# A change to a kernel

A Trainium2 kernel in raw Bass. Each change is traced through the code before it is run; then its result is given, and at the end why.

## The inputs

From the reference program:

~~~python
D_MODEL = 1024
BATCH = 1
SEQ = 512
DEPTH = 2
CHUNK = 64
Q_BLOCK = 128
MIX_WIDTH = D_MODEL
FOX_HEADS = 8
FOX_HEAD_DIM = 64
FOX_WIDTH = FOX_HEADS * FOX_HEAD_DIM
RET_HEADS = 4
RET_HEAD_DIM = 128
RET_WIDTH = RET_HEADS * RET_HEAD_DIM
IN_WIDTH = 3 * FOX_WIDTH + FOX_HEADS + 4 * RET_WIDTH
ROPE_BASE = 10000.0
N_GROUPS = 4
EXPERTS_PER_GROUP = 8
N_EXPERTS = N_GROUPS * EXPERTS_PER_GROUP
TOP_K_INNER = 2
D_EXPERT = D_MODEL // 2
DISPATCH_BLOCK = 128
RMS_EPS = 1e-6
kernel_name = 'hybrid_fox_retnet_hmoe_trunk'
_drawn_inputs = setup_inputs
def setup_inputs(seed: int = 0) -> dict:
    key = jax.random.key(seed)
    ks = jax.random.split(key, 14)
    f32 = jnp.float32
    def nrm(k, shape, scale):
        return jax.random.normal(k, shape, f32) * scale
    return {
        'x': nrm(ks[0], (BATCH, SEQ, D_MODEL), 1.0),
        'norm_mix_w': 1.0 + nrm(ks[1], (DEPTH, D_MODEL), 0.1),
        'w_in': nrm(ks[2], (DEPTH, D_MODEL, IN_WIDTH), D_MODEL ** -0.5),
        'fox_forget_b': jax.random.uniform(ks[3], (DEPTH, FOX_HEADS), f32, 1.0, 3.0),
        'w_out': nrm(ks[4], (DEPTH, MIX_WIDTH, D_MODEL), MIX_WIDTH ** -0.5),
        'norm_ffn_w': 1.0 + nrm(ks[5], (DEPTH, D_MODEL), 0.1),
        'w_router_group': nrm(ks[6], (DEPTH, D_MODEL, N_GROUPS), D_MODEL ** -0.5),
        'b_router_group': nrm(ks[7], (DEPTH, N_GROUPS), 0.01),
        'w_router_expert': nrm(ks[8], (DEPTH, D_MODEL, N_EXPERTS), D_MODEL ** -0.5),
        'b_router_expert': nrm(ks[9], (DEPTH, N_EXPERTS), 0.01),
        'w_expert_gate': nrm(ks[10], (DEPTH, N_EXPERTS, D_MODEL, D_EXPERT), D_MODEL ** -0.5),
        'w_expert_up': nrm(ks[11], (DEPTH, N_EXPERTS, D_MODEL, D_EXPERT), D_MODEL ** -0.5),
        'w_expert_down': nrm(ks[12], (DEPTH, N_EXPERTS, D_EXPERT, D_MODEL), D_EXPERT ** -0.5),
        'norm_final_w': 1.0 + nrm(ks[13], (D_MODEL,), 0.1),
    }
def setup_inputs(seed=0):
    import zlib
    import numpy as np
    out = dict(_drawn_inputs(seed))
    spreads = {}
    factors = {'b_router_group': 3.272}
    for name, (base, spread) in spreads.items():
        noise = np.random.default_rng([zlib.crc32(name.encode()), seed]).standard_normal(out[name].shape)
        drawn = base * np.exp(spread * noise) if base else spread * noise
        out[name] = __import__('jax').numpy.asarray(drawn.astype(out[name].dtype))
    for name, factor in factors.items():
        out[name] = (out[name] * factor).astype(out[name].dtype)
    return out
~~~

## The kernel

This version passes the check below. Parts that the changes do not touch are left out, as marked.

~~~python
import numpy as np
import concourse.bass as bass
from concourse import mybir
from contextlib import ExitStack
F32 = mybir.dt.float32
F32R = mybir.dt.float32r
I16 = mybir.dt.int16
I32 = mybir.dt.int32
ALU = mybir.AluOpType
ACT = mybir.ActivationFunctionType
AX = mybir.AxisListType
P = 128
DEPTH, T, D = 2, 512, 1024
NT = T // P
KC = D // P
FH, FD = 8, 64
RH, RD = 4, 128
CHUNK = 64
NG, EPG, TOPK = 4, 8, 2
NE = NG * EPG
DE = D // 2
EPS = 1e-6
ROPE_BASE = 10000.0
NEG = -3.0e38
SLOTS = 64
N_SMALL = 6 * DEPTH + 2 * (DEPTH - 1)
MAXBLK = T // SLOTS
NOV = max(k for k in range(NE * MAXBLK)
          if min(k, NE) * (SLOTS + 1) + max(k - NE, 0) * SLOTS <= T * TOPK)
NMORE = NOV + NOV % 2
NCOL = NE + NMORE
EMPTY = 2 * T
assert T & (T - 1) == 0
EXPERT = 2 * KC * DE + (DE // P) * D
RING = 3
TAIL = NE % RING or RING
SLAB = KC * P
HT0 = 0
KT0 = HT0 + 2 * KC * T
FV0 = EXPERT
RQ0 = FV0 + NT * 512
RK0 = RQ0 + RH * T
RV0 = RK0 + RH * T
RG0 = RV0 + NT * 512
DK0 = RG0 + RH * T
RAW, CUT = 2, 3
WR0 = 2 * EXPERT
WS0 = WR0 + RAW * SLAB
FP = FH // 2
QT0 = 3 * EXPERT - FH * T
WO0 = WR0
WK0 = RING * EXPERT
MX0 = WK0
PB0 = MX0 + KC * T
PLEN = P * NT * (NT + 1) // 2
PB2, PB3 = KT0 + FP * T, QT0 + FP * T
CA0 = PB2 + PLEN
PT0 = PB0 + 2 * PLEN
TA0 = PT0 + PLEN
CS0 = TA0 + 2 * T
AREA = CS0 + 2 * T
XN0 = PT0
XG0 = PB0
XT0 = XG0 + 3 * 512
SG0 = XT0 + 512
HH0 = SG0 + 256
HX0 = HH0 + 256
YH0 = HX0 + 256
OH0 = YH0 + 4 * 512
assert PLEN <= (RH - 1) * T and OH0 + 2 * T <= AREA and DK0 + RH * T <= 2 * EXPERT and KT0 + FH * T <= EXPERT
assert KC * T <= FH * T and KC * 512 <= KC * T
assert CA0 + T <= EXPERT and PB3 + PLEN <= 3 * EXPERT
assert WS0 + 2 * CUT * SLAB <= QT0 and WO0 + KC * D <= QT0
FN0 = EXPERT
FW0 = WR0
def pblk(qb):
    return P * qb * (qb + 1) // 2
def tblk(j):
    return sum(T - P * i for i in range(j))
def const_layout():
    parts = [("ident", P), ("mask", P), ("ones", P), ("lower", P), ("slot", P),
             ("g", NG), ("o", EPG), ("over", MAXBLK - 1), ("step", MAXBLK - 1), ("blk", NMORE),
             ("row", TOPK * NT), ("off", 1), ("eps", 1), ("one", 1), ("head", FH)]
    at, out = 0, {}
    for name, n in parts:
        out[name] = (at, at + n)
        at += n
    return out, at
CONST, NCONST = const_layout()
def constants():
    p = np.arange(P)
    c = np.zeros((P, NCONST), np.float32)
    def put(name, v):
        c[:, CONST[name][0]:CONST[name][1]] = v
    put("ident", np.eye(P))
    put("mask", np.where(p[:, None] >= p[None, :], 0.0, NEG))
    put("ones", 1.0)
    put("lower", p[:, None] < p[None, :])
    put("slot", p % SLOTS)
    put("g", np.arange(NG) - NG)
    put("o", np.arange(EPG) - EPG)
    put("over", SLOTS * np.arange(1, MAXBLK) + 1)
    put("step", SLOTS * np.arange(1, MAXBLK))
    put("blk", np.arange(NMORE) + 1)
    tok = p[:, None] + P * np.arange(NT)[None]
    put("row", np.concatenate([tok] * TOPK, axis=1) - EMPTY)
    put("off", (EMPTY + T * (p >= SLOTS))[:, None])
    put("eps", EPS)
    put("one", 1.0)
    put("head", p[:, None] % 32 == np.arange(FH)[None])
    half = RD // 2
    inv = (np.float32(1.0) / (np.float32(ROPE_BASE) ** (np.arange(half, dtype=np.float32) / np.float32(half)))).astype(np.float32)
    ang = inv[:, None] * np.arange(T, dtype=np.float32)[None, :]
    cos, sin = np.cos(ang), np.sin(ang)
    cs = np.concatenate([np.concatenate([cos, cos]), np.concatenate([-sin, sin])], axis=1).astype(np.float32)
    lg = np.log(1.0 - 2.0 ** (-5.0 - np.arange(RH)))
    l, j = np.arange(P)[:, None], np.arange(T)[None, :]
    power = np.where(l // CHUNK == j // CHUNK, np.abs(j - l), j - l)
    live = (l // CHUNK) <= (j // CHUNK)
    decay = np.where(live[None], np.exp(lg[:, None, None] * power[None]), 0.0) * RD ** -0.5
    decay = decay.transpose(1, 0, 2).reshape(P, RH * T).astype(np.float32)
    number = np.broadcast_to(np.arange(T), (P, T)).astype(np.int16)
    return {"const": c, "rope": cs, "decay": decay, "number": np.ascontiguousarray(number)}
KINDS = ("fq", "fk", "fv", "rq", "rk", "rv", "rg")
FF_COL = 3 * FH * FD
UNITS = ([("ff",)] + [(kind, i) for kind in ("fv", "rv") for i in range(4)]
         + [(kind, i) for i in range(4) for kind in ("fq", "fk")]
         + [(kind, i) for kind in ("rq", "rk", "rg") for i in range(4)])
COLUMN = {("ff",): FF_COL}
COLUMN.update({(kind, i): 512 * n + (0 if kind in ("fv", "rv") else P * i) + (FH if n >= 3 else 0)
               for n, kind in enumerate(KINDS) for i in range(4)})
NU = len(UNITS)
def steps():
    out = [("normT", c) for c in range(KC)]
    first = 1 + 8 + 4
    out += UNITS[:first]
    for n, unit in enumerate(UNITS[first:]):
        m, j = n // NT, n % NT
        out += [("S", m, j), unit]
        if m:
            out += [("PT", 2 * m - 2, j), ("PT", 2 * m - 1, j)]
            if j:
                out += [("PV", m - 1, j - 1)]
            elif m > 1:
                out += [("PV", m - 2, NT - 1)]
    last = [("PT", FH - 2), ("PT", FH - 1)]
    out += [("RS", 0, 0), ("RS", 0, 1)] + [(*h, 0) for h in last] + [("PV", FP - 2, 3), ("RS", 0, 2)]
    out += [(*h, 1) for h in last] + [("PV", FP - 1, 0)]
    out += [(*h, 2) for h in last] + [("RS", 0, 3), ("PV", FP - 1, 1)]
    out += [(*h, 3) for h in last] + [("RS", 1, 0), ("PV", FP - 1, 2), ("RS", 1, 1), ("PV", FP - 1, 3)]
    out += [("RS", 1, 2), ("RS", 1, 3)]
    leading = [[("mh", 0), ("ws", 0), ("ws", 1)], [("mh", 1), ("mh", 2), ("ws", 2), ("ws", 3)],
               [("mh", 3), ("mh", 4), ("ws", 4), ("ws", 5)], [("mh", 5), ("ws", 6), ("ws", 7)]]
    rest = [[], [("ml", 0)], [("ml", 1), ("ml", 2)], [("ml", 3), ("ml", 4)]]
    for r in range(RH):
        if r and r + 1 < RH:
            out += [("RS", r + 1, j) for j in range(NT)]
        out += rest[r] + [("RV", r)]
        if r:
            out += [("RN", r - 1)]
        out += leading[r]
    for i in range(4):
        for stage in range(3):
            at = out.index(("gate", i, stage - 1) if stage else ("rg", i)) + 2
            while out[at][0] not in ("S", "PT", "RS") or out[at][2] % 2:
                at += 1
            out.insert(at, ("gate", i, stage))
    out += [("begin", 0, 0), ("ml", 5), ("RN", RH - 1), ("mh", 6), ("ml", 6), ("begin", 0, 1), ("mh", 7), ("ml", 7)]
    out += [("wo", 0, 0), ("wo", 0, 1), ("wo", 1, 0), ("wo", 1, 1), ("fT", 0, 0), ("fT", 0, 1),
            ("wo", 2, 0), ("wo", 2, 1), ("lg", 0, 0), ("lg", 0, 1), ("fT", 1, 0), ("fT", 1, 1), ("wo", 3, 0),
            ("fT", 2, 0), ("fT", 2, 1), ("lg", 1, 0), ("lg", 1, 1), ("fT", 3, 0), ("lg", 2, 0), ("lg", 2, 1),
            ("lg", 3, 0), ("wo", 3, 1), ("fT", 3, 1), ("lg", 3, 1), ("rank",), ("table",), ("wtab",)]
    return out
STEPS = steps()
def banks():
    acc, uses, where = 0, [0] * 8, {}
    for s in STEPS + [("more",)]:
        kind = s[0]
        if kind in ("gate", "mh", "ml", "ws"):
            continue
        if kind == "begin":
            s = ("wo", *s[1:])
        if kind in ("S", "fv", "rv"):
            if kind == "S":
                made = [(("S", 2 * s[1] + i, s[2]), 2 + i) for i in range(2)]
            elif s[1] == 0:
                made = [(("v", kind, t), (2, 3, 4, 5)[t] if kind == "fv" else (6, 7, 2, 3)[t]) for t in range(NT)]
            else:
                made = []
            for name, b in made:
                where[name] = (b, uses[b])
                uses[b] += 1
            continue
        if kind == "PT":
            b = 4 + s[1] % 2
        elif kind == "PV":
            s = ("O", s[1])
            b = 6 + s[1] % 2
        elif kind == "normT":
            b = s[1]
        elif kind == "RS":
            b = 2 + (s[2] if s[1] else s[2] % 2)
        elif kind == "RV":
            b = 6 + s[1] % 2
        elif kind == "RN":
            b = 4 + s[1] % 2
        elif kind == "lg":
            s, b = s[:2], 2 + s[1] % 2
        elif kind == "fT":
            b = 4 + (2 * s[1] + s[2]) % 4
        elif kind == "rank":
            b = 5
        elif kind == "table":
            b = 4
        elif kind == "wtab":
            b = 6
        elif kind == "more":
            b = 7
        elif s not in where:
            b = acc % 2
            acc += 1
        if s not in where:
            where[s] = (b, uses[b])
            uses[b] += 1
    return where, uses
WHERE, USES = banks()
def trunk_kernel(nc, x, norm_mix_w, w_in, fox_forget_b, w_out, norm_ffn_w, w_router_group, b_router_group,
                 w_router_expert, b_router_expert, w_expert_gate, w_expert_up, w_expert_down, norm_final_w,
                 const, rope, decay, number, out):
    with ExitStack() as ctx:
        def sb(name, shape, dt=F32):
            return ctx.enter_context(nc.sbuf_tensor(name, shape, dt))
        def sem(name):
            return ctx.enter_context(nc.semaphore(name))
        rows_dram = nc.dram_tensor("rows", [2 * T, 512], F32, kind="Internal").ap()
        area = sb("area", [P, AREA])
        area_base = nc.sbuf_base - 4 * AREA
        xres = sb("xres", [P, NT, D])
        kst = sb("kst", [P, NCONST])
        rtw = sb("rtw", [P, DEPTH, KC, NG + NE])
        rtb = sb("rtb", [P, DEPTH, NG + NE])
        nmw = sb("nmw", [P, DEPTH, KC])
        nfw = sb("nfw", [P, DEPTH, KC])
        nfe = sb("nfe", [P, DEPTH, KC])
        fgb = sb("fgb", [FH, DEPTH])
        stat = sb("stat", [P, 32])
        sums = sb("sums", [P, 2, P], F32R)
        head = sb("head", [P, FH], F32R)
        rowsum = sb("rowsum", [P, 16])
        gath = sb("gath", [P, NCOL], I32)
        slot_tok = sb("slot_tok", [P, NCOL])
        slot_w = sb("slot_w", [P, NCOL])
        gcur = sb("gcur", [P, 1], I32)
        tokn = sb("tokn", [P, T], I16)
        ovn = sb("ovn", [1, 1], I32)
        ove = sb("ove", [1, NOV], I32)
        def k(name):
            return kst[:, CONST[name][0]:CONST[name][1]]
        def at(start, n, parts=P):
            return area[0:parts, start:start + n]
        def split(name, start, shape):
            return nc.alloc_sbuf_tensor_at(name, [P, *shape], F32R, offset=area_base + 4 * start)
        h_hi = split("h_hi", HT0, [KC, T])
        h_lo = split("h_lo", HT0 + KC * T, [KC, T])
        w_hi = [split(f"w_hi{i}", WS0 + 2 * i * SLAB, [KC, P]) for i in range(CUT)]
        w_lo = [split(f"w_lo{i}", WS0 + (2 * i + 1) * SLAB, [KC, P]) for i in range(CUT)]
        qT = at(QT0, FP * T).rearrange("p (m t) -> p m t", m=FP)
        kT = at(KT0, FP * T).rearrange("p (m t) -> p m t", m=FP)
        forget = split("forget", CA0, [T])
        fv = at(FV0, NT * 512).rearrange("p (t n) -> p t n", t=NT)
        rq = at(RQ0, RH * T).rearrange("p (h t) -> p h t", h=RH)
        rk = at(RK0, RH * T).rearrange("p (h t) -> p h t", h=RH)
        rv = at(RV0, NT * 512).rearrange("p (t n) -> p t n", t=NT)
        rg = at(RG0, RH * T).rearrange("p (h t) -> p h t", h=RH)
        dk = at(DK0, RH * T).rearrange("p (h t) -> p h t", h=RH)
        slab = [at(WR0 + i * SLAB, SLAB).rearrange("p (c n) -> p c n", c=KC) for i in range(RAW)]
        mix_hi, mix_lo = split("mix_hi", KT0, [KC, T]), split("mix_lo", MX0, [KC, T])
        wo_hi = [split("wo_hi0", QT0, [KC, 512]), split("wo_hi1", HT0, [KC, 512])]
        wo_lo = [split(f"wo_lo{i}", WO0 + i * KC * 512, [KC, 512]) for i in range(2)]
        wo = [at(WO0 + i * KC * 512, KC * 512).rearrange("p (c n) -> p c n", c=KC) for i in range(2)]
        mixed = at(MX0, KC * T).rearrange("p (c t) -> p c t", c=KC)
        xn_mix = at(MX0, NT * D).rearrange("p (t n) -> p t n", t=NT)
        prob = [at(start, PLEN) for start in (PB0, PB0 + PLEN, PB2, PB3)]
        probT = [at(PT0, PLEN), at(DK0 + T, PLEN)]
        tmp = [at(TA0 + i * T, T) for i in range(2)]
        cos, sin = at(CS0, T), at(CS0 + T, T)
        hT2 = [at(PB0 + i * D, D).rearrange("p (c t) -> p c t", c=KC) for i in range(2)]
        xn2 = [at(XN0 + i * D, D) for i in range(2)]
        wexp = [(at(s * EXPERT, 2 * KC * DE).rearrange("p (g c n) -> p g c n", g=2, c=KC),
                 at(s * EXPERT + 2 * KC * DE, (DE // P) * D).rearrange("p (c n) -> p c n", n=D))
                for s in range(RING)]
        xg = [at(XG0 + i * 512, 512) for i in range(3)]
        xT = at(XT0, 512).rearrange("p (j h s) -> p j h s", j=4, h=2)
        sg, hh = at(SG0, 256), at(HH0, 256)
        hx = at(HX0, 256).rearrange("p (j h s) -> p j h s", j=2, h=2)
        y_hi = [split(f"y_hi{i}", YH0 + i * 1024, [512]) for i in range(2)]
        y_lo = [split(f"y_lo{i}", YH0 + i * 1024 + 512, [512]) for i in range(2)]
        onehot = [split(f"onehot{i}", OH0 + i * T, [T]) for i in range(2)]
        negc = at(TA0, T, FH)
        free = [MX0]
        def rt(*shape):
            n = int(np.prod(shape))
            v = at(free[0], n)
            free[0] += n
            if len(shape) == 1:
                return v
            names = "abcd"[:len(shape)]
            return v.rearrange(f"p ({' '.join(names)}) -> p {' '.join(names)}",
                               **{c: s for c, s in zip(names, shape)})
        def rt_one_pass(name, *shape):
            start = -(-free[0] // 8) * 8
            free[0] = start + int(np.prod(shape))
            return split(name, start, list(shape))
        lgt = rt(NT, NG + NE)
        em = rt(NT, NG, EPG)
        ein, ef, o1, o2 = rt(NT, EPG), rt(NT, EPG), rt(NT, EPG), rt(NT, EPG)
        gf, og = rt(NT, NG), rt(NT, NG)
        chosen = rt_one_pass("chosen", NT + 1, NE)
        assert free[0] - MX0 >= NOV * NE
        cmp_blk = at(MX0, NOV * NE).rearrange("p (a b) -> p a b", b=NE)
        gs = rt(NT, NG)
        a12 = rt(TOPK, NT, NG, EPG)
        a1, a2 = a12[:, 0, :, :, :], a12[:, 1, :, :, :]
        gmax, gsum, m1, m2, i1, ed, wden = (rt(NT) for _ in range(7))
        wk = rt(TOPK, NT)
        cnt = rt(NE)
        ovc, cum, ovb = rt(NE), rt(NE), rt(NE)
        cmp_ov = rt(NE, MAXBLK - 1)
        hot_w = at(free[0], TOPK * NT * NE).rearrange("p (a b) -> p a b", b=NE)
        rsel = rt(TOPK, NT, NE)
        pick = rt(2, TOPK, NT)
        cmp_st = rt(TOPK * NT, MAXBLK - 1)
        blkno, rmod, colno, morethan = (rt(TOPK * NT) for _ in range(4))
        ovef = rt(NOV)
        cmp_col = rt(TOPK * NT, NMORE)
        hot_slot = rt_one_pass("hot_slot", TOPK * NT, P)
        hot_exp = rt_one_pass("hot_exp", TOPK * NT, NE)
        hot_more_w = at(free[0] - TOPK * NT * NE, TOPK * NT * NMORE).rearrange("p (a b) -> p a b", b=NMORE)
        hot_more = rt_one_pass("hot_more", TOPK * NT, NMORE)
        wbig = rt(512).rearrange("p (j h s) -> p j h s", j=4, h=2)
        wbig_flat = wbig.rearrange("p j h s -> p (j h s)")
        assert free[0] <= PB0
        bank = [ctx.enter_context(nc.psum_tensor(f"bank{i}", [P, 512], F32)) for i in range(8)]
        full = [sem(f"bank{i}_full") for i in range(8)]
        freed = [sem(f"bank{i}_free") for i in range(8)]
        s_const, s_small = sem("const_loaded"), sem("small_loaded")
        s_first = sem("first_layer_small_loaded")
        s_x = [sem(f"x{t}_loaded") for t in range(NT)]
        s_slab = [sem(f"slab{i}_loaded") for i in range(RAW)]
        s_whi, s_wlo = sem("slab_hi_ready"), sem("slab_lo_ready")
        s_hhi = sem("input_hi_ready")
        s_wo = [sem(f"w_out{i}_loaded") for i in range(2)]
        s_woh, s_wol = sem("w_out_hi_ready"), sem("w_out_lo_ready")
        s_mh, s_ml = sem("mixed_hi_ready"), sem("mixed_lo_ready")
        s_decay, s_rope = sem("decay_loaded"), sem("rope_loaded")
        s_fz = sem("forget_gate_abs_ready")
        s_fl = sem("forget_gate_ln_ready")
        s_ffc = sem("forget_sums_ready")
        s_fz0 = sem("forget_rows_cleared")
        s_fhi, s_flo = sem("forget_sums_hi_ready"), sem("forget_sums_lo_ready")
        s_vm = sem("value_slab_done")
        s_rstd = sem("rstd_ready")
        s_xn = sem("xn_ready")
        s_max = sem("row_max_ready")
        s_exp = sem("exp_done")
# ... lines 366 to 417 left out
        def result(name, layer):
            b, n = WHERE[name]
            return b, layer * USES[b] + n + 1
        def is_full(eng, name, layer):
            b, n = result(name, layer)
            eng.wait_ge(full[b], n)
        def is_taken(eng, name, layer):
            b, n = result(name, layer)
            eng.wait_ge(freed[b], 2 * n)
        def may_fill(eng, name, layer):
            b, n = result(name, layer)
            if not isinstance(n, int) or n > 1:
                eng.wait_ge(freed[b], 2 * (n - 1))
        def spread_use(layer, e, t):
            return 2 * (layer * NE + e) + t // 2 + 1
        block = ctx.enter_context(nc.Block())
        @block.sync
        def _(sp):
# ... lines 436 to 441 left out
            def load_slab(layer, n):
                g = layer * NU + n
                if g >= RAW:
                    sp.wait_ge(s_wlo, g - RAW + 1)
                c = COLUMN[UNITS[n]]
                if UNITS[n][0] in ("fv", "rv"):
                    r = 2 * P * UNITS[n][1]
                    sp.dma_start(slab[g % RAW].rearrange("p c n -> p (c n)").rearrange("p (c n) -> p c n", c=2),
                                 w_in[layer, r:r + 2 * P, c:c + 512].rearrange("(c p) n -> p c n", p=P)
# ... lines 451 to 454 left out
            def load_norms(l):
                if l:
                    sp.dma_start(nmw[:, l, :], norm_mix_w[l].rearrange("(c p) -> p c", p=P),
                                 allow_slow_non_contiguous=True).then_inc(s_small, 16)
                    sp.dma_start(fgb[:, l:l + 1], fox_forget_b[l].rearrange("(h a) -> h a", a=1)
                                 ).then_inc(s_small, 16)
                sp.dma_start(nfw[:, l, :], norm_ffn_w[l].rearrange("(c p) -> p c", p=P),
                             allow_slow_non_contiguous=True).then_inc(s_small, 16)
                sp.dma_start(nfe[:, l, :].rearrange("p (h j) -> p h j", h=2),
                             norm_ffn_w[l].rearrange("(h p j) -> p h j", h=2, j=4)).then_inc(s_small, 16)
            def load_router(l):
                sp.dma_start(rtw[:, l, :, 0:NG], w_router_group[l].rearrange("(c p) n -> p c n", p=P)
                             ).then_inc(s_small, 16)
                sp.dma_start(rtw[:, l, :, NG:], w_router_expert[l].rearrange("(c p) n -> p c n", p=P)
                             ).then_inc(s_small, 16)
                sp.dma_start(rtb[:, l, 0:NG], b_router_group[l:l + 1, :].broadcast_to([P, NG])
                             ).then_inc(s_small, 16)
                sp.dma_start(rtb[:, l, NG:], b_router_expert[l:l + 1, :].broadcast_to([P, NE])
                             ).then_inc(s_small, 16)
            def down_rows(layer, e):
                return w_expert_down[layer, bass.ds(e, 1), :, :].rearrange("a (b p j) n -> p (a b) (j n)", b=2, p=P)
            def load_rows(layer, e, slot, half, i):
                c0, c1 = KC // 2 * half, KC // 2 * (half + 1)
                weight = (w_expert_gate, w_expert_up)[i]
                sp.dma_start(wexp[slot][0][:, i, c0:c1, :].rearrange("p c n -> p (c n)"),
                             weight[layer, bass.ds(e, 1), P * c0:P * c1, :]
                             .rearrange("a (p c) n -> p (a c n)", p=P)).then_inc(s_w[slot][half], 16)
            def load_gate_up(layer, e, slot):
                for half in range(2):
                    for i in range(2):
                        load_rows(layer, e, slot, half, i)
            def load_down(layer, e, slot):
                sp.dma_start(wexp[slot][1].rearrange("p (b j) n -> p b (j n)", b=2), down_rows(layer, e)
                             ).then_inc(s_w[slot][2], 16)
            for layer in range(DEPTH):
# ... lines 490 to 507 left out
                def load_w_out(i):
                    sp.dma_start(wo[i], w_out[layer, :, 512 * i:512 * (i + 1)].rearrange("(c p) n -> p c n", p=P)
                                 ).then_inc(s_wo[i], 16)
                is_full(sp, UNITS[-1], layer)
                load_w_out(0)
                is_full(sp, ("O", FH // 2 - 1), layer)
# ... lines 514 to 533 left out
                def load_expert(e, slot):
                    for half, used in enumerate((s_gh, s_gu)):
                        sp.wait_ge(used, e + (layer * NE - RING + 1))
                        for i in range(2):
                            load_rows(layer, e, slot, half, i)
                    sp.wait_ge(s_yf, e + (layer * NE - RING + 1))
                    load_down(layer, e, slot)
# ... lines 541 to 553 left out
                with sp.If(n_more > 0):
                    with sp.Fori(0, NOV) as j:
                        with sp.If(n_more > j):
                            ex = sp.value_load(ove[0:1, bass.ds(j, 1)], min_val=0, max_val=NE - 1)
                            sp.wait_ge(o["idx"], j + 1)
                            for i, weight in enumerate((w_expert_gate, w_expert_up)):
                                sp.dma_start(wexp[0][0][:, i, :, :].rearrange("p (h c) n -> p h (c n)", h=2),
                                             weight[layer, bass.ds(ex, 1), :, :]
# ... lines 562 to 599 left out
                def gather(e):
                    pool.indirect_dma_start(out=xg[e % 3], out_offset=None, in_=rows_dram,
                                            in_offset=bass.IndirectOffsetOnAxis(ap=gath[:, e:e + 1], axis=0),
                                            bounds_check=2 * T - 1, oob_is_err=False).then_inc(s_gat[e % 3], 16)
                    pool.sem_inc(s_gi, 1)
# ... lines 605 to 634 left out
        def _(act):
            chain = [0]
            def link(ins):
                chain[0] += 1
                ins.then_inc(s_act, 1)
                act.wait_ge(s_act, chain[0])
            def rstd(src, t, junk, sig):
                link(nc.scalar.activation(junk, src, ACT.Square, accum_out=stat[:, t:t + 1]))
                link(nc.scalar.activation(stat[:, 8 + t:9 + t], stat[:, t:t + 1], ACT.Ln, bias=k("eps"),
                                          scale=1.0 / D))
                nc.scalar.activation(stat[:, 16 + t:17 + t], stat[:, 8 + t:9 + t], ACT.Exp, scale=-0.5
                                     ).then_inc(sig, 1)
# ... lines 647 to 651 left out
            for layer in range(DEPTH):
                def split_slab(n, layer=layer):
                    g = layer * NU + n
                    act.wait_ge(s_slab[g % RAW], 16 * (g // RAW + 1))
                    nc.scalar.activation(w_hi[g % CUT][:, :, :], slab[g % RAW], ACT.Copy).then_inc(s_whi, 1)
# ... lines 657 to 663 left out
                if layer == 0:
                    for n in range(RAW):
                        split_slab(n)
                    for i, name in enumerate(("lower", "ones")):
                        nc.scalar.activation(sums[:, i, :], k(name), ACT.Copy).then_inc(s_sums, 1)
                    nc.scalar.activation(head[:, :], k("head"), ACT.Copy).then_inc(s_sums, 1)
# ... lines 670 to 674 left out
                for s in STEPS:
# ... lines 676 to 717 left out
                    elif kind == "rg":
                        b, n = result(s, layer)
                        is_full(act, s, layer)
                        nc.scalar.activation(rg[:, s[1], :], bank[b][:, :], ACT.Copy).then_inc(freed[b], 2)
                    elif kind == "gate" and s[2] == 0:
                        buf = tmp[s[1] % 2]
                        act.wait_ge(s_gabs, layer * RH + s[1] + 1)
                        link(nc.scalar.activation(buf, buf, ACT.Exp))
                        nc.scalar.activation(buf, buf, ACT.Ln, bias=k("one")).then_inc(s_gln, 1)
                    elif kind == "gate" and s[2] == 1:
                        buf = tmp[s[1] % 2]
                        act.wait_ge(s_glog, layer * RH + s[1] + 1)
# ... lines 730 to 742 left out
                    elif kind == "PT":
# ... lines 744 to 746 left out
                        nc.scalar.activation(probT[h % 2][:, tblk(j):tblk(j) + T - P * j], bank[b][:, P * j:T], ACT.Copy
                                             ).then_inc(freed[b], 2)
                    elif kind == "PV" and s[2] == NT - 1:
                        m = s[1]
                        b, n = result(("O", m), layer)
# ... lines 752 to 783 left out
                    elif kind == "wo" and s[2] == 1:
# ... lines 785 to 788 left out
                        rstd(xres[:, t, :], t, xn2[t % 2], s_rstd2)
                    if s in UNITS and UNITS.index(s) + CUT < NU:
                        if kind in ("fv", "rv"):
                            if s[1] < 3:
                                act.wait_ge(s_vm, layer * 6 + (0 if kind == "fv" else 3) + s[1] + 1)
                        else:
                            is_full(act, s, layer)
                        split_slab(UNITS.index(s) + CUT)
                act.wait_ge(s_rin, 2 * layer + 1)
                nc.scalar.activation(ed, ed, ACT.Exp).then_inc(s_rexp, 1)
# ... lines 799 to 835 left out
        def _(dve):
            chain = [0]
            def link(ins):
                chain[0] += 1
                ins.then_inc(s_dve, 1)
                dve.wait_ge(s_dve, chain[0])
            tt, ts, red = nc.vector.tensor_tensor, nc.vector.tensor_scalar, nc.vector.tensor_reduce
            def ffn_rows(layer, t):
                dve.wait_ge(s_rstd2, layer * NT + t + 1)
                ts(xn2[t % 2].rearrange("p (h j q) -> p h j q", h=2, j=4),
                   xres[:, t, :].rearrange("p (h q j) -> p h j q", h=2, j=4), stat[:, 16 + t:17 + t], None, ALU.mult
                   ).then_inc(s_xn2, 1)
            def over(v, n):
                return v.unsqueeze(1).broadcast_to([P, n, v.shape[1]])
            def each(v, n):
                return v.unsqueeze(len(v.shape)).broadcast_to([*v.shape, n])
            def first_of(scores, best, index, onehot, scratch, n):
                link(tt(scratch, scores, each(best, n), ALU.is_equal))
                link(tt(scratch, scratch, over(index, NT), ALU.mult))
                link(red(i1, scratch, AX.X, ALU.min))
                link(tt(onehot, over(index, NT), each(i1, n), ALU.is_equal))
            a12f = a12.rearrange("p k t g e -> p k t (g e)")
            def picked(i, v):
                link(tt(rsel, a12f, v, ALU.mult))
                link(red(pick[:, i, :, :], rsel, AX.X, ALU.add))
                return pick[:, i, :, :].rearrange("p k t -> p (k t)")
            def rows_of(layer, name, c0, c1):
                b, n = result(name, layer)
                is_full(dve, name, layer)
                ts(gath[:, c0:c1], bank[b][:, 0:c1 - c0], k("off"), None, ALU.add).then_inc(freed[b], 1)
                return ts(slot_tok[:, c0:c1], bank[b][:, 0:c1 - c0], float(EMPTY), None, ALU.add)
# ... lines 867 to 879 left out
            def route(layer):
                g_log = lgt[:, :, 0:NG]
                e_log = lgt[:, :, NG:].rearrange("p t (g e) -> p t g e", g=NG)
                link(red(gmax, g_log, AX.X, ALU.max))
                first_of(g_log, gmax, k("g"), og, gf, NG)
                link(tt(em, e_log, each(og, EPG), ALU.mult))
                link(red(ein, em.rearrange("p t g e -> p t e g"), AX.X, ALU.add))
                link(red(m1, ein, AX.X, ALU.max))
                first_of(ein, m1, k("o"), o1, ef, EPG)
                link(nc.vector.scalar_tensor_tensor(out=ein, in0=o1, scalar=NEG, in1=ein, op0=ALU.mult, op1=ALU.add))
                link(red(m2, ein, AX.X, ALU.max))
                first_of(ein, m2, k("o"), o2, ef, EPG)
                for a, o_ in ((a1, o1), (a2, o2)):
# ... lines 893 to 914 left out
            def normalise(layer, t):
                dve.wait_ge(s_rstd, layer * NT + t + 1)
                ts(xn_mix[:, t, :], xres[:, t, :], stat[:, 16 + t:17 + t], None, ALU.mult).then_inc(s_xn, 1)
            def final_rows(t):
                if t == 1:
                    dve.wait_ge(s_fw, 16)
                dve.wait_ge(s_rstd, DEPTH * NT + t + 1)
                nc.vector.scalar_tensor_tensor(out=at(FN0 + t * D, D), in0=xres[:, t, :], scalar=stat[:, 16 + t:17 + t],
                                               in1=at(FW0, D), op0=ALU.mult, op1=ALU.mult).then_inc(s_fin, 1)
# ... lines 924 to 950 left out
            for layer in range(DEPTH):
# ... lines 952 to 957 left out
                for s in STEPS:
# ... lines 959 to 966 left out
                    elif kind == "ff":
# ... lines 968 to 972 left out
                        link(ts(at(PB0 + 3 * T, T, FH), z, -1.0, None, ALU.mult))
                        tt(az, z, at(PB0 + 3 * T, T, FH), ALU.max).then_inc(s_fz, 1)
                        link(ts(z, z, 0.0, None, ALU.min))
                        dve.wait_ge(s_fl, layer + 1)
# ... lines 977 to 989 left out
                    elif kind in ("rq", "rk"):
# ... lines 991 to 1000 left out
                        rot += 1
                    elif kind == "gate":
                        i = s[1]
                        if layer == 0 and s[1:] == (RH - 1, 2):
# ... lines 1005 to 1022 left out
                    elif kind == "S":
# ... lines 1024 to 1026 left out
                        for h, row in heads:
# ... lines 1028 to 1030 left out
                            link(tt(diag, diag, k("mask"), ALU.add))
                            red(rowsum[:, row % 2:row % 2 + 1], bank[b][:, 0:P * (qb + 1)], AX.X, ALU.max, negate=True
                                ).then_inc(s_max, 1)
                        for h, row in heads:
# ... lines 1035 to 1040 left out
                            ts(pr, pr, share, None, ALU.mult).then_inc(s_prob, 1)
                    elif kind == "RS":
                        r, j = s[1], s[2]
                        b, n = result(s, layer)
# ... lines 1045 to 1095 left out
                def take_input(e):
                    dve.wait_ge(s_xtf, layer * NE + e + 1)
                    tt(at(XT0, 512), bank[0][:, :], wbig_flat, ALU.mult).then_inc(s_xt, 1)
                def gated_product():
                    return tt(hh.rearrange("p (j q) -> p j q", j=2), sg.rearrange("p (q j) -> p j q", j=2),
                              bank[1][:, 256:512].rearrange("p (q j) -> p j q", j=2), ALU.mult)
                def low_part(e, weight):
                    return nc.vector.scalar_tensor_tensor(out=y_lo[e % 2][:, :], in0=bank[3][:, :], scalar=weight,
                                                          in1=y_hi[e % 2][:, :].bitcast(F32), op0=ALU.mult,
                                                          op1=ALU.subtract)
                def slot_one_hot(e, token):
                    return ts(onehot[e % 2][:, :], tokn[:, :], token, None, ALU.is_equal)
                def add_spread(e, t):
                    for half in range(2):
                        i = 2 * (t % 2) + half
                        u = spread_use(layer, e, t)
                        if u > 2:
                            dve.wait_ge(s_sa[i], u - 2)
                        dve.wait_ge(s_sf[i], u)
                        xs = xres[:, t, 512 * half:512 * (half + 1)]
                        tt(xs, xs, bank[4 + i][:, :], ALU.add).then_inc(s_sa[i], 1)
# ... lines 1117 to 1186 left out
        def _(pe):
            mm, tr = nc.tensor.matmul, nc.tensor.transpose
            ident = k("ident")
            def table(o, hot_col, n, ready=None):
                for i in range(TOPK * NT):
                    if ready is not None and i % NT == 0:
                        pe.wait_ge(s_hots, ready + i // NT + 1)
                    last = mm(o[:, 0:n], hot_slot[:, i, :], hot_col[:, i, 0:n], start=(i == 0),
                              stop=(i == TOPK * NT - 1))
                return last
            def weight_table(o, hot_col):
                for i in range(TOPK * NT):
                    last = mm(o, hot_slot[:, i, :].bitcast(F32), hot_col[:, i, :], start=(i == 0),
                              stop=(i == TOPK * NT - 1))
                return last
            pe.wait_ge(s_const, 32)
            for layer in range(DEPTH):
                srow = layer * FH * NT
                for s in STEPS:
                    kind = s[0]
                    if kind in ("gate", "mh", "ml", "ws"):
                        continue
                    if kind in ("PV", "lg"):
                        name, first = ("O" if kind == "PV" else kind, s[1]), s[2] == 0
                    elif kind == "begin":
                        name, first = ("wo", *s[1:]), True
                    else:
                        name, first = s, s[:2] != ("wo", 0)
                    if kind not in ("S", "fv", "rv"):
                        b, n = result(name, layer)
                        o = bank[b]
                        if first:
                            may_fill(pe, name, layer)
                    if kind == "normT":
                        if s[1] == KC - 1:
                            early = [(0, range(4)), (0, (4, 5)), (1, range(6)), (0, (6, 7)), (1, (6, 7))]
                            for n, (t, chunks) in enumerate(early + [(2, range(KC)), (3, range(KC))]):
                                pe.wait_ge(s_xn, NT * layer + t + 1)
                                if layer and n in (1, 3):
# ... lines 1226 to 1233 left out
                    elif kind in ("fv", "rv"):
                        g, part = layer * NU + UNITS.index(s), s[1]
                        pe.wait_ge(s_wlo, g + 1)
                        hi, lo = (w[g % CUT][:, :, :].rearrange("p c n -> p (c n)") for w in (w_hi, w_lo))
# ... lines 1238 to 1252 left out
                        continue
                    elif s in UNITS:
                        g = layer * NU + UNITS.index(s)
                        pe.wait_ge(s_wlo, g + 1)
                        hi, lo = w_hi[g % CUT], w_lo[g % CUT]
# ... lines 1258 to 1282 left out
                    elif kind == "PT":
# ... lines 1284 to 1286 left out
                        for qb in range(j, NT):
                            last = tr(o[:, P * qb:P * (qb + 1)],
                                      prob[h % 4][:, pblk(qb) + P * j:pblk(qb) + P * (j + 1)], ident)
                    elif kind == "PV":
                        m, j = s[1], s[2]
                        for i in range(2):
# ... lines 1293 to 1296 left out
                        for i in range(2):
                            h = 2 * m + i
                            last = mm(o[FD * i:FD * (i + 1), P * j:T], fv[:, j, FD * h:FD * (h + 1)],
                                      probT[i][:, tblk(j):tblk(j) + T - P * j], start=(j == 0), stop=(j == NT - 1))
                    elif kind == "RS":
                        r, j = s[1], s[2]
                        pe.wait_ge(s_rot, layer * 2 * RH + RH + r + 1)
                        last = mm(o[:, P * j:T], rk[:, r, P * j:P * (j + 1)], rq[:, r, P * j:T], start=True, stop=True)
                    elif kind == "RV":
                        r = s[1]
                        for t in range(NT):
                            is_taken(pe, ("v", "rv", t), layer)
                            is_taken(pe, ("RS", r, t), layer)
                        for j in range(NT):
                            last = mm(o[:, P * j:T], rv[:, j, RD * r:RD * (r + 1)],
# ... lines 1312 to 1354 left out
                    elif kind == "wtab":
                        pe.wait_ge(s_wtin, layer + 1)
                        last = weight_table(o[:, 0:NE], hot_w)
                    if kind == "PV":
                        done = s[2] == NT - 1
                    elif kind == "lg":
# ... lines 1361 to 1368 left out
                def input_transpose(e):
                    pe.wait_ge(s_gat[e % 3], 16 * (layer * per(e % 3) + e // 3 + 1))
                    for j in range(4):
                        last = tr(bank[0][:, P * j:P * (j + 1)], xg[e % 3][:, P * j:P * (j + 1)], ident)
                    last.then_inc(s_xtf, 1)
                def spread(parity, t):
                    for w_, part in enumerate((y_hi[parity], y_lo[parity])):
                        for half in range(2):
                            rows = slice(SLOTS * half, SLOTS * (half + 1))
                            yield mm(bank[4 + 2 * (t % 2) + half][:, :], onehot[parity][rows, P * t:P * (t + 1)],
                                     part[rows, :], start=(w_ == 0), stop=(w_ == 1))
                def spread_block(e, tiles):
                    g = layer * NE + e + 1
                    pe.wait_ge(s_oh, g)
                    pe.wait_ge(s_yl, g)
                    for t in tiles:
                        for half in range(2):
                            u = spread_use(layer, e, t)
                            if u > 1:
                                pe.wait_ge(s_sa[2 * (t % 2) + half], u - 1)
                        made = list(spread(e % 2, t))
                        for half in range(2):
                            made[2 + half].then_inc(s_sf[2 * (t % 2) + half], 1)
                def gate_up(slot, before_half=None):
                    w = wexp[slot][0]
                    for c in range(KC):
                        if before_half is not None and c % (KC // 2) == 0:
                            before_half(c // (KC // 2))
                        for half in range(2):
                            last = mm(bank[1][SLOTS * half:SLOTS * (half + 1), :], xT[:, c % 4, c // 4, :],
                                      w[:, :, c, 256 * half:256 * (half + 1)], start=(c == 0), stop=(c == KC - 1))
                        if before_half is not None and c == KC // 2 - 1:
                            last.then_inc(s_gh, 1)
                    return last
                def hidden_transpose():
                    for j in range(2):
                        last = tr(bank[2][:, P * j:P * (j + 1)], hh[:, P * j:P * (j + 1)], ident)
                    return last
                def down(slot):
                    w = wexp[slot][1]
                    for c in range(4):
                        for half in range(2):
                            last = mm(bank[3][SLOTS * half:SLOTS * (half + 1), :], hx[:, c % 2, c // 2, :],
                                      w[:, c, 512 * half:512 * (half + 1)], start=(c == 0), stop=(c == 3))
                    return last
                def per(i):
                    return len(range(i, NE, RING))
# ... lines 1416 to 1477 left out
_INS = ["x", "norm_mix_w", "w_in", "fox_forget_b", "w_out", "norm_ffn_w", "w_router_group", "b_router_group",
        "w_router_expert", "b_router_expert", "w_expert_gate", "w_expert_up", "w_expert_down", "norm_final_w"]
def kernel(**inputs):
# ... lines 1481 to 1486 left out
    for name, a in [(n, _np.ascontiguousarray(inputs[n])) for n in _INS] + list(constants().items()):
        arrays[f"in_{name}_dram"] = a
        args[name] = nc.dram_tensor(f"in_{name}_dram", a.shape, _mybir.dt.from_np(a.dtype), kind="ExternalInput").ap()
    args["out"] = nc.dram_tensor("out_dram", (1, T, D), F32, kind="ExternalOutput").ap()
# ... lines 1491 to 1494 left out
~~~

## The check

Each version is built for the chip and then run in the instruction-level simulator with its race detector on. The run must end, and the outputs must be finite and agree with the reference within bounds. A version can fail by a data race, a semaphore race, a deadlock, NaN or inf, wrong values, a read of memory that it has not written, or a refusal by the build. The simulator fills memory that was never written with NaN and refuses most reads of bytes that still belong to an earlier tile. The race detector takes semaphore waits and drains, with what follows from them, as order. Queue order serves between TensorE's matmuls and transposes, except in the row-tile case below; on another engine it does not order a compute instruction's write after an earlier compute instruction's read, whatever the distance. It also counts as data races, when nothing orders them, two engines on one PSUM bank and 32-partition quadrant, reads included; two matmuls from different row tiles of one tiling mode into one bank and quadrant; and two Pool instructions in which different Q7 cores both read or both write the same 16 partitions, the cores being counted from each operand's start partition. A wait on an engine's compute instruction covers its earlier compute instructions. Most reads of SBUF or PSUM bytes last written under another tensor's name are refused, padding included.

## Change 1, to the kernel above

~~~diff
--- before.py
+++ after.py
@@ -132,9 +132,9 @@
 NU = len(UNITS)
 def steps():
     out = [("normT", c) for c in range(KC)]
-    first = 1 + 8 + 4
+    first = 1 + 8 + 2
     out += UNITS[:first]
-    for n, unit in enumerate(UNITS[first:]):
+    for n, unit in enumerate(UNITS[first:-2]):
         m, j = n // NT, n % NT
         out += [("S", m, j), unit]
         if m:
@@ -144,11 +144,11 @@
             elif m > 1:
                 out += [("PV", m - 2, NT - 1)]
     last = [("PT", FH - 2), ("PT", FH - 1)]
-    out += [("RS", 0, 0), ("RS", 0, 1)] + [(*h, 0) for h in last] + [("PV", FP - 2, 3), ("RS", 0, 2)]
-    out += [(*h, 1) for h in last] + [("PV", FP - 1, 0)]
-    out += [(*h, 2) for h in last] + [("RS", 0, 3), ("PV", FP - 1, 1)]
-    out += [(*h, 3) for h in last] + [("RS", 1, 0), ("PV", FP - 1, 2), ("RS", 1, 1), ("PV", FP - 1, 3)]
-    out += [("RS", 1, 2), ("RS", 1, 3)]
+    out += [UNITS[-2]] + [(*h, 0) for h in last] + [("PV", FP - 2, 3), ("RS", 0, 0)]
+    out += [(*h, 1) for h in last] + [("PV", FP - 1, 0), UNITS[-1]]
+    out += [(*h, 2) for h in last] + [("RS", 0, 1), ("PV", FP - 1, 1)]
+    out += [(*h, 3) for h in last] + [("RS", 0, 2), ("PV", FP - 1, 2), ("RS", 0, 3), ("PV", FP - 1, 3)]
+    out += [("RS", 1, j) for j in range(NT)]
     leading = [[("mh", 0), ("ws", 0), ("ws", 1)], [("mh", 1), ("mh", 2), ("ws", 2), ("ws", 3)],
                [("mh", 3), ("mh", 4), ("ws", 4), ("ws", 5)], [("mh", 5), ("ws", 6), ("ws", 7)]]
     rest = [[], [("ml", 0)], [("ml", 1), ("ml", 2)], [("ml", 3), ("ml", 4)]]
@@ -162,6 +162,8 @@
     for i in range(4):
         for stage in range(3):
             at = out.index(("gate", i, stage - 1) if stage else ("rg", i)) + 2
+            if i >= 2 and not stage:
+                at = max(at, out.index(("gate", i - 2, 2)) + 1)
             while out[at][0] not in ("S", "PT", "RS") or out[at][2] % 2:
                 at += 1
             out.insert(at, ("gate", i, stage))
~~~

### Trace

1. The hunks, in order.
- `first = 1 + 8 + 2` and `UNITS[first:-2]`: fq1 and fk1 leave the prefix and the last two units leave the S loop. This touches the step order of qT, kT, rq, rk and rg, the unit banks 0/1 and the weight slab stream.
- The tail lists: rg2 goes before PT(6,0), rg3 after PV(3,0), and RS(0,j) moves later. Banks 2/3 (RS), 4/5 (PT), 6/7 (PV) and 0/1 (rg).
- The gate insertion gains a lower bound for i >= 2. This touches `tmp[i % 2]` and s_gabs, s_gln, s_glog.

2. Is every unit emitted once? UNITS holds ff at 0, fv 1-4, rv 5-8, fq0 fk0 ... fq3 fk3 at 9-16, rq 17-20, rk 21-24, rg 25-28, so NU = 29. The prefix is 0-10. The slice is 11-26, which is 16 units, so n = 0..15 and m = 0..3 as before. `UNITS[-2]` is rg2 and `UNITS[-1]` is rg3. The count is 11 + 16 + 2 = 29, in unchanged order.

3. Does S(m, j) still follow its operands?
- m=0: fq0 and fk0 are in the prefix. The loop runs S00 fq1, S01 fk1, S02 fq2, S03 fk2.
- m=1: S10 fq3, S11 fk3, S12 rq0, S13 rq1. fq1 and fk1 came at n=0,1.
- m=2: fq2/fk2 came at n=2,3, before S20 at n=8.
- m=3: fq3/fk3 came at n=4,5, before S30 at n=12.

The S wait on PE is left out. Each pair precedes its S step, so a wait by name targets an earlier step. No printed line outside `steps()` uses this `first`.

4. Do bank numbers and use counts hold? `banks()` recomputes them from STEPS. Units alternate by `acc % 2` in the same order, so rg2 and rg3 keep their banks, and the wo banks follow as before. Bank 2 gets its S uses, then RS00, RS02, RS10. Bank 3 gets S, RS01, RS03, RS11. Bank 4 gets all PT of even heads, then RS12; bank 5 odd heads, then RS13. O(2) is on 6 and O(3) on 7. The per-bank sequences equal the old ones, and `may_fill` waits for `2 * (n - 1)` on each. rg3 fills after rg1 is freed by ScalarE's `then_inc(freed[b], 2)`, which is an earlier step. This closes.

5. Does the slab stream stall? ScalarE at unit index u runs `split_slab(u + CUT)`, CUT = 3 by `RAW, CUT = 2, 3`. Layer 0 has `for n in range(RAW)` plus left-out lines for the third. At rg0 (25) it splits 28; at 26 and later the guard `UNITS.index(s) + CUT < NU` is false. So slab 28 is split well before rg3, and PE's `pe.wait_ge(s_wlo, g + 1)` looks back. w index 28 % 3 = 1 was last read by unit 25, which ScalarE waits for by `is_full(act, s, layer)`. load_slab waits only on s_wlo counts, in unit order. No forward wait shows.

6. Can w_out overwrite live weights, now that rg3 is later? `wo[0]` spans WR0..WR0+4096, that is both raw slabs and w_hi/w_lo[0]. SP first does `is_full(sp, UNITS[-1], layer)`, which names rg3 wherever it stands. `load_w_out(0)` follows that, and SP's next wait is O(3). PE matmuls start and complete in program order, by the Trainium skill's TensorE page, so rg3 full covers every earlier unit. h_hi at HT0 is reused by wo_hi1 in the ws steps, all after RV0, hence after rg3.

7. The tail: rg2, PT60, PT70, PV23, RS00, PT61, PT71, PV30, rg3, PT62, PT72, RS01, PV31, PT63, PT73, RS02, PV32, RS03, PV33, RS10..RS13. Each PV(3,j) follows PT(6,j) and PT(7,j). PT(6,0) overwrites the probT[0] chunk read by PV(2,0), which is issued at n=13. PV(2,3) reads chunk 3 and comes before PT(6,3). PE order plus a wait for the PT result covers the earlier PV. ScalarE's exact wait is left out.

8. Does RS00 before rg3 hurt a buffer? The destination of the RS product is left out. mix_hi covers PB2 and wo_hi0 covers PB3 from the mh/ws steps on, while RS2 and RS3 still run, so the layout suggests prob[0] and prob[1]. Their last readers are PT(4,3) and PT(5,3) at n=15, ahead of RS00 in both orders. Were it the h area, rg3 would still be reading it; no printed alias puts scores there. PE waits for `RH + r + 1` rotations; all eight happen by rk3 (n=13).

9. Decay. probT[1] is DK0+512..DK0+1792, while head 0's decay is DK0..DK0+512, disjoint. RS(1,*), which needs later heads, follows PV33. The load itself is left out.

10. Gates, inserted by hand.
- gate00: rg0+2 is PT(5,2), even, so before it.
- gate01: passes PV21, S33, rg1, PT43, PT53, PV22, rg2, and lands before PT60. gate02 lands before PT70.
- gate10: also before PT60, after gate01. gate11 before PT70, after gate02. gate12 before RS00.
- gate20: rg2+2 would be gate10, ahead of gate02; the bound moves the start to after gate02, and it lands before PT70 after gate11. Even unbounded, the loop would next meet PT60, so gate20 would precede gate02 and clobber tmp[0]. The bound prevents this.
- gate21 before RS00 after gate12; gate22 before PT62.
- gate30: rg3+2 is PT62, and gate12 is earlier; it lands after gate22. gate31 before PT72, gate32 before RS02.

11. The gate order is 00, 01, 10, 02, 11, 20, 12, 21, 22, 30, 31, 32. By the same procedure the old list gives 00 before PT50, 01 and 10 before S32, 02, 11, 20 before PT42, 12, 21 before PT52, 22, 30 before RS00, 31 before PT60, 32 before PT70: the same order. The s_gabs and s_glog counts (`layer * RH + s[1] + 1`) therefore meet in head order. The VectorE pair gate02, gate20 on tmp[0], with gate11 between, is as close as before; its waits are left out, but their targets stay earlier steps.

12. Could tmp be hit by something else? The rotations end at rk3, before rg0. Of the RS steps, only RS00 newly falls while tmp[0] holds gate 2 (between stages 1 and 2). RS01 falls with gate 3 live. The RS body is left out; its scores need PLEN words, more than one tmp buffer, and banks feed it directly. gate32 precedes RN, the consumer of rg, by far. rg3's evacuation precedes gate30 on ScalarE.

13. Weighing. No fault is found; dependencies point only to earlier steps and the bank sequences are equal. The riskiest access is gate20's write of tmp[0], now bounded by `at = max(at, out.index(("gate", i - 2, 2)) + 1)`. The residual risk sits in left-out S, RS and gate lines. The forecast is a pass.

Verdict before the run: it passes the check (chance of passing: 83 in 100).

### Result

The version passed the check. It also gave the right result on a Trainium2 chip.

## Why change 1 passed

A near version deadlocked:

~~~text
DeadlockException: Deadlock detected!
simulate(): machine quiescent with 33 timeline(s) still parked — deadlock:
  core 0 I-156: parked on SemWait { wait: SyncWait { sync_type: semaphore, id: 100, ant_name: Some("bank0_full"), wait_mode: sem_ge_imm, wait_value: Some(12), wait_reg: None }, receive_overhead_ns: 0 }
  core 0 I-1849: parked on SemWait { wait: SyncWait { sync_type: semaphore, id: 150, ant_name: Some("gate_abs_ready"), wait_mode: sem_ge_imm, wait_value: Some(3), wait_reg: None }, receive_overhead_ns: 8 }
[cut]
~~~

From that version to this one:

~~~diff
--- before.py
+++ after.py
@@ -163,4 +163,6 @@
         for stage in range(3):
             at = out.index(("gate", i, stage - 1) if stage else ("rg", i)) + 2
+            if i >= 2 and not stage:
+                at = max(at, out.index(("gate", i - 2, 2)) + 1)
             while out[at][0] not in ("S", "PT", "RS") or out[at][2] % 2:
                 at += 1
~~~

The easy place to break is the insertion of the gate steps. Moving rg2 to the tail, just before `("PT", 6, 0)`, makes gate (0, 1) and gate (1, 0) land right behind it. Without the bound, the search for gate (2, 0) starts at gate (1, 0) and stops before `("PT", 6, 0)`, while gate (0, 2) stands after that PT. Both gates use `tmp[s[1] % 2]`, that is `tmp[0]`. `at = max(at, out.index(("gate", i - 2, 2)) + 1)` puts gate (2, 0) after (0, 2). The order becomes 00, 01, 10, 02, 11, 20, 12, 21, 22, 30, 31, 32, the same as in the earlier passing kernel, which kept it by its spacing alone.

The near version lacks only that bound. Its `gate_abs_ready` wait for 3 is ScalarE's `layer * RH + s[1] + 1` with layer 0 and gate 2: ScalarE stands in gate (2, 0), ahead of its remaining gate work. VectorE likely waits there for `tmp[0]` to be finished by gate (0, 2); its wait is left out. `bank0_full` at 12 is rg3's result on bank 0, likely SP's `is_full(sp, UNITS[-1], layer)`, a consequence. The rule comes from the code's buffer parity and the message.

The trace in hindsight. The forecast was right. Step 10 decided it: it placed every gate correctly and named the bound. One statement in it is false: "gate20 would precede gate02 and clobber tmp[0]". The order part holds, but the near version's run stopped with a wait for `gate_abs_ready` at 3, so the waits blocked instead of letting the write through. Step 11's two gate orders recount correctly, as do the unit counts of step 2 and the slab indices of step 5. Steps 3, 7, 8, 9, 11 and 12 rested partly on left-out lines: the S waits, the PT wait, the RS destination, the decay load and the VectorE gate body. The passing run settles those doubts for the checker. The right result on the chip was also observed.

To carry over. When a step list is reordered and helper steps are placed by searching from their producer, list the placed order by hand and check that each stage 0 on a shared two-buffer slot comes after the last stage of its previous user. Out of order, the in-order engine streams can block each other.
